# Half-at-a-time accumulation of the attention value projections in PSUM, and a wider schedule for the Mamba-2 heads

A Trainium2 kernel in raw Bass, reviewed for correctness before it was run.

## The reference

~~~python
import math
import jax
import jax.numpy as jnp
from jax import lax
import numpy as np
D_MODEL = 1024
BATCH = 1
SEQ = 512
DEPTH = 1
A_HEADS = 4
A_QK_DIM = 64
A_V_DIM = 128
A_WIDTH = A_HEADS * A_V_DIM
B_WIDTH = 512
B_CONV = 3
C_HEADDIM = 64
C_WIDTH = 512
C_HEADS = C_WIDTH // C_HEADDIM
C_GROUPS = 2
C_HPG = C_HEADS // C_GROUPS
C_STATE = 128
C_CONV = 4
C_CONV_CH = C_WIDTH + 2 * C_GROUPS * C_STATE
DT_MIN = 1e-3
DT_MAX = 1e-1
D_HEADS = 4
D_HEAD_DIM = 128
D_WIDTH = D_HEADS * D_HEAD_DIM
Q_BLOCK = 128
N_BRANCH = 4
BRANCH_WIDTH = 512
CHUNK = 64
D_FF = 2816
FFN_CONV = 3
EPS = 1e-6
NEG = -1e30
SPLITS = (A_HEADS * A_QK_DIM, A_HEADS * A_QK_DIM, A_WIDTH, A_WIDTH, A_HEADS, A_HEADS,
          B_WIDTH, B_WIDTH, B_WIDTH,
          C_WIDTH, C_CONV_CH, C_HEADS,
          D_WIDTH, D_WIDTH, D_WIDTH,
          N_BRANCH * D_MODEL)
P_IN = sum(SPLITS)
SPLIT_POINTS = tuple(int(v) for v in np.cumsum(SPLITS)[:-1])
kernel_name = 'hybrid_gated_mlstm_shortconv_ssd_stickbreak'
def rmsnorm(x, g):
    xf = x.astype(jnp.float32)
    y = xf * lax.rsqrt(jnp.mean(xf * xf, axis=-1, keepdims=True) + EPS)
    return (y * g.astype(jnp.float32)).astype(x.dtype)
def causal_dwconv(x, w):
    K = w.shape[0]
    S = x.shape[1]
    xp = jnp.pad(x, ((0, 0), (K - 1, 0), (0, 0)))
    out = xp[:, 0:S] * w[0]
    for j in range(1, K):
        out = out + xp[:, j:j + S] * w[j]
    return out
def to_chunks(t):
    Bn, S = t.shape[0], t.shape[1]
    return jnp.moveaxis(t.reshape(Bn, S // CHUNK, CHUNK, *t.shape[2:]), 1, 0)
def from_chunks(t):
    nc, Bn, L = t.shape[0], t.shape[1], t.shape[2]
    return jnp.moveaxis(t, 0, 1).reshape(Bn, nc * L, *t.shape[3:])
def mlstm(q, k, v, o, ig, fg, norm_g):
    f32 = jnp.float32
    Bn, S = q.shape[0], q.shape[1]
    q = q.reshape(Bn, S, A_HEADS, A_QK_DIM).astype(f32) * (A_QK_DIM ** -0.5)
    k = k.reshape(Bn, S, A_HEADS, A_QK_DIM).astype(f32)
    v = v.reshape(Bn, S, A_HEADS, A_V_DIM).astype(f32)
    ig = ig.astype(f32)
    lf = jax.nn.log_sigmoid(fg.astype(f32))
    qc = jnp.swapaxes(to_chunks(q), 2, 3)
    kc = jnp.swapaxes(to_chunks(k), 2, 3)
    vc = jnp.swapaxes(to_chunks(v), 2, 3)
    igc = jnp.swapaxes(to_chunks(ig), 2, 3)
    lfc = jnp.swapaxes(to_chunks(lf), 2, 3)
    tri = jnp.tril(jnp.ones((CHUNK, CHUNK), dtype=bool))
    def step(carry, xs):
        C, n, m = carry
        qx, kx, vx, ix, fx = xs
        b = jnp.cumsum(fx, axis=-1)
        logD = jnp.where(tri, b[..., :, None] - b[..., None, :] + ix[..., None, :], NEG)
        inter = b + m[..., None]
        m_t = jnp.maximum(inter, jnp.max(logD, axis=-1))
        Dm = jnp.exp(logD - m_t[..., None])
        inter_s = jnp.exp(inter - m_t)
        Sm = jnp.einsum('bhtk,bhsk->bhts', qx, kx) * Dm
        num = jnp.einsum('bhts,bhsv->bhtv', Sm, vx) + inter_s[..., None] * jnp.einsum('bhtk,bhkv->bhtv', qx, C)
        den = jnp.sum(Sm, axis=-1) + inter_s * jnp.einsum('bhtk,bhk->bht', qx, n)
        h = num / jnp.maximum(jnp.abs(den), jnp.exp(-m_t))[..., None]
        bL = b[..., -1]
        logw = bL[..., None] - b + ix
        m_new = jnp.maximum(bL + m, jnp.max(logw, axis=-1))
        w = jnp.exp(logw - m_new[..., None])
        sc = jnp.exp(bL + m - m_new)
        C = sc[..., None, None] * C + jnp.einsum('bhs,bhsk,bhsv->bhkv', w, kx, vx)
        n = sc[..., None] * n + jnp.einsum('bhs,bhsk->bhk', w, kx)
        return (C, n, m_new), h
    init = (jnp.zeros((Bn, A_HEADS, A_QK_DIM, A_V_DIM), f32),
            jnp.zeros((Bn, A_HEADS, A_QK_DIM), f32),
            jnp.zeros((Bn, A_HEADS), f32))
    _, h = lax.scan(step, init, (qc, kc, vc, igc, lfc))
    h = from_chunks(jnp.swapaxes(h, 2, 3))
    h = h * lax.rsqrt(jnp.mean(h * h, axis=-1, keepdims=True) + EPS)
    h = h.reshape(Bn, S, A_WIDTH) * norm_g.astype(f32)
    return (jax.nn.sigmoid(o.astype(f32)) * h).astype(o.dtype)
def short_conv_mixer(bg, cg, xb, conv_w):
    return bg * causal_dwconv(cg * xb, conv_w)
def ssd_scan(x, dt, A, Bm, Cm):
    f32 = jnp.float32
    Bn = x.shape[0]
    tri = jnp.tril(jnp.ones((CHUNK, CHUNK), dtype=bool))
    def step(h, xs):
        xx, dd, bb, cc = xs
        a = jnp.cumsum(dd * A, axis=1)
        seg = a[:, :, None] - a[:, None, :]
        Ldec = jnp.exp(jnp.where(tri[:, :, None, None], seg, NEG))
        CB = jnp.einsum('btgn,bsgn->btsg', cc, bb)
        y_diag = jnp.einsum('btsg,btsgh,bsgh,bsghp->btghp', CB, Ldec, dd, xx)
        y_off = jnp.einsum('btgn,bghpn->btghp', cc, h) * jnp.exp(a)[..., None]
        a_last = a[:, -1]
        wdec = jnp.exp(a_last[:, None] - a) * dd
        h = h * jnp.exp(a_last)[..., None, None] + jnp.einsum('bsgn,bsgh,bsghp->bghpn', bb, wdec, xx)
        return h, y_diag + y_off
    h0 = jnp.zeros((Bn, C_GROUPS, C_HPG, C_HEADDIM, C_STATE), f32)
    _, y = lax.scan(step, h0, (to_chunks(x), to_chunks(dt), to_chunks(Bm), to_chunks(Cm)))
    return from_chunks(y)
def mamba2_mixer(z, xbc, dt_raw, conv_w, conv_b, dt_bias, a_log, d_skip, norm_g):
    f32 = jnp.float32
    Bn, S = z.shape[0], z.shape[1]
    xbc = jax.nn.silu(causal_dwconv(xbc, conv_w) + conv_b).astype(f32)
    xs = xbc[..., :C_WIDTH].reshape(Bn, S, C_GROUPS, C_HPG, C_HEADDIM)
    Bm = xbc[..., C_WIDTH:C_WIDTH + C_GROUPS * C_STATE].reshape(Bn, S, C_GROUPS, C_STATE)
    Cm = xbc[..., C_WIDTH + C_GROUPS * C_STATE:].reshape(Bn, S, C_GROUPS, C_STATE)
    dt = jax.nn.softplus(dt_raw.astype(f32) + dt_bias.astype(f32)).reshape(Bn, S, C_GROUPS, C_HPG)
    A = -jnp.exp(a_log.astype(f32)).reshape(C_GROUPS, C_HPG)
    y = ssd_scan(xs, dt, A, Bm, Cm)
    y = y + d_skip.astype(f32).reshape(C_GROUPS, C_HPG)[..., None] * xs
    y = y.reshape(Bn, S, C_WIDTH) * jax.nn.silu(z.astype(f32))
    return rmsnorm(y, norm_g).astype(z.dtype)
def stick_breaking_attention(q, k, v):
    f32 = jnp.float32
    Bn, S = q.shape[0], q.shape[1]
    def heads(t):
        return t.reshape(Bn, S, D_HEADS, D_HEAD_DIM).transpose(0, 2, 1, 3).astype(f32)
    qh = heads(q) * (D_HEAD_DIM ** -0.5)
    kh = heads(k)
    vh = heads(v)
    nb = S // Q_BLOCK
    qb = qh.reshape(Bn, D_HEADS, nb, Q_BLOCK, D_HEAD_DIM).transpose(2, 0, 1, 3, 4)
    key_pos = jnp.arange(S)
    def block(args):
        qblk, start = args
        z = jnp.einsum('bhtd,bhsd->bhts', qblk, kh)
        t_pos = start + jnp.arange(Q_BLOCK)
        mask = key_pos[None, :] < t_pos[:, None]
        log_rest = jnp.where(mask, jax.nn.log_sigmoid(-z), 0.0)
        shifted = jnp.concatenate([log_rest[..., 1:], jnp.zeros_like(log_rest[..., :1])], axis=-1)
        R = lax.cumsum(shifted, axis=3, reverse=True)
        A = jnp.where(mask, jnp.exp(jax.nn.log_sigmoid(z) + R), 0.0)
        return jnp.einsum('bhts,bhsd->bhtd', A, vh)
    starts = jnp.arange(nb) * Q_BLOCK
    out = lax.map(block, (qb, starts))
    out = out.transpose(1, 0, 3, 2, 4).reshape(Bn, S, D_WIDTH)
    return out.astype(q.dtype)
def conv_glu_mlp(x, w_up, conv_w, conv_b, w_down):
    h = causal_dwconv(x @ w_up, conv_w) + conv_b
    g, u = jnp.split(h, 2, axis=-1)
    return (jax.nn.silu(g) * u) @ w_down
def setup_inputs(seed: int = 0) -> dict:
    key = jax.random.key(seed)
    ks = jax.random.split(key, 22)
    f32 = jnp.float32
    def nrm(k, shape, scale):
        return jax.random.normal(k, shape, f32) * scale
    def gain(k, shape):
        return 1.0 + 0.1 * jax.random.normal(k, shape, f32)
    dt0 = jnp.exp(jax.random.uniform(ks[9], (DEPTH, C_HEADS), f32, math.log(DT_MIN), math.log(DT_MAX)))
    return {
        'x': nrm(ks[0], (BATCH, SEQ, D_MODEL), 1.0),
        'mix_norm_g': gain(ks[1], (DEPTH, D_MODEL)),
        'w_in': nrm(ks[2], (DEPTH, D_MODEL, P_IN), D_MODEL ** -0.5),
        'a_igate_b': nrm(ks[3], (DEPTH, A_HEADS), 0.1),
        'a_fgate_b': jnp.linspace(3.0, 6.0, A_HEADS, dtype=f32)[None, :] + nrm(ks[4], (DEPTH, A_HEADS), 0.1),
        'a_norm_g': gain(ks[5], (DEPTH, A_WIDTH)),
        'b_conv_w': nrm(ks[6], (DEPTH, B_CONV, B_WIDTH), B_CONV ** -0.5),
        'c_conv_w': nrm(ks[7], (DEPTH, C_CONV, C_CONV_CH), C_CONV ** -0.5),
        'c_conv_b': nrm(ks[8], (DEPTH, C_CONV_CH), 0.02),
        'c_dt_bias': jnp.log(jnp.expm1(dt0)),
        'c_a_log': jnp.log(jax.random.uniform(ks[10], (DEPTH, C_HEADS), f32, 1.0, 16.0)),
        'c_d_skip': gain(ks[11], (DEPTH, C_HEADS)),
        'c_norm_g': gain(ks[12], (DEPTH, C_WIDTH)),
        'w_lift': nrm(ks[13], (DEPTH, N_BRANCH, BRANCH_WIDTH, D_MODEL), BRANCH_WIDTH ** -0.5),
        'w_out': nrm(ks[14], (DEPTH, D_MODEL, D_MODEL), D_MODEL ** -0.5),
        'ffn_norm_g': gain(ks[15], (DEPTH, D_MODEL)),
        'w_up': nrm(ks[16], (DEPTH, D_MODEL, 2 * D_FF), D_MODEL ** -0.5),
        'ffn_conv_w': nrm(ks[17], (DEPTH, FFN_CONV, 2 * D_FF), FFN_CONV ** -0.5),
        'ffn_conv_b': nrm(ks[18], (DEPTH, 2 * D_FF), 0.02),
        'w_down': nrm(ks[19], (DEPTH, D_FF, D_MODEL), D_FF ** -0.5),
        'final_norm_g': gain(ks[20], (D_MODEL,)),
    }
def reference(x, mix_norm_g, w_in, a_igate_b, a_fgate_b, a_norm_g, b_conv_w, c_conv_w, c_conv_b,
              c_dt_bias, c_a_log, c_d_skip, c_norm_g, w_lift, w_out, ffn_norm_g, w_up,
              ffn_conv_w, ffn_conv_b, w_down, final_norm_g):
    Bn, S = x.shape[0], x.shape[1]
    for l in range(DEPTH):
        xn = rmsnorm(x, mix_norm_g[l])
        p = xn @ w_in[l]
        (aq, ak, av, ao, ai, af, bb, bc, bx, cz, cxbc, cdt,
         sq, sk, sv, gates) = jnp.split(p, SPLIT_POINTS, axis=-1)
        ya = mlstm(aq, ak, av, ao, ai + a_igate_b[l], af + a_fgate_b[l], a_norm_g[l])
        yb = short_conv_mixer(bb, bc, bx, b_conv_w[l])
        yc = mamba2_mixer(cz, cxbc, cdt, c_conv_w[l], c_conv_b[l], c_dt_bias[l], c_a_log[l],
                          c_d_skip[l], c_norm_g[l])
        yd = stick_breaking_attention(sq, sk, sv)
        ycat = jnp.stack([ya, yb, yc, yd], axis=2)
        lifted = jnp.einsum('bsie,ied->bsid', ycat, w_lift[l])
        g = jax.nn.sigmoid(gates.reshape(Bn, S, N_BRANCH, D_MODEL))
        merged = jnp.einsum('bsid,bsid->bsd', g, lifted)
        x = x + merged @ w_out[l]
        x = x + conv_glu_mlp(rmsnorm(x, ffn_norm_g[l]), w_up[l], ffn_conv_w[l], ffn_conv_b[l], w_down[l])
    return rmsnorm(x, final_norm_g)
_drawn_inputs = setup_inputs
def setup_inputs(seed=0):
    import zlib
    import numpy as np
    out = dict(_drawn_inputs(seed))
    spreads = {}
    factors = {'a_igate_b': 8.0, 'c_conv_b': 5.022, 'ffn_conv_b': 4.88}
    for name, (base, spread) in spreads.items():
        noise = np.random.default_rng([zlib.crc32(name.encode()), seed]).standard_normal(out[name].shape)
        drawn = base * np.exp(spread * noise) if base else spread * noise
        out[name] = jnp.asarray(drawn.astype(out[name].dtype))
    for name, factor in factors.items():
        out[name] = (out[name] * factor).astype(out[name].dtype)
    return out
~~~

## The kernel before

This version passed the check below.

Parts that the change does not touch are left out, as marked.

~~~python
from contextlib import ExitStack
import numpy as np
import concourse.bass as bass
from concourse import mybir
ALU = mybir.AluOpType
ACT = mybir.ActivationFunctionType
F32 = mybir.dt.float32
F32R = mybir.dt.float32r
P = 128
T = 512
D = 1024
KD = D // P
FF = 2816
NFF = FF // P
NB = T // P
BLK_W = [T - P * j for j in range(NB)]
BLK_O = [sum(BLK_W[:j]) for j in range(NB)]
PACK = sum(BLK_W)
EPS = 1e-6
NEG = -1e30
A_HEADS, C_HEADS, D_HEADS = 4, 8, 4
A_SCALE = 64 ** -0.5
D_SCALE = 128 ** -0.5
U_DQ, U_DK, U_DV = 0, 4, 8
U_SMALL = 12
U_AQ, U_AK, U_AV, U_AO = 13, 15, 17, 21
U_XBC, U_GL_D, U_Z, U_B = 25, 33, 45, 49
U_GL_A, U_GL_B, U_GL_C = 61, 73, 85
U_OUT = 97
U_UP = U_OUT + KD
U_DOWN = U_UP + 2 * NFF
N_STREAM = U_DOWN
DOWN_K = [6, 6, 5, 5]
DOWN_K0 = [0, 6, 12, 17]
N_UNITS = U_DOWN + 4 * KD
RING = 4
GL = {U_GL_D: 0, U_GL_A: 1, U_GL_B: 0, U_GL_C: 1}
D_AT = [12 + 4 * h for h in range(D_HEADS)]
A_AT = [33 + 4 * h for h in range(A_HEADS)]
C_T = 52
C_AT = [C_T + 2 + 2 * h for h in range(C_HEADS)]
C_Y = [C_AT[2 * p + 1] + 1 for p in range(4)]
C_SQ = C_Y[3] + 2
V_MIX, V_FFN, V_FIN, V_AG = 0, 8, 16, 24
V_BCW, V_CCW, V_CCB, V_CNG, V_DSK = 28, 40, 72, 80, 84
V_FCW = 88
N_VEC = V_FCW + 4 * 2 * NFF
def front_tiles():
    made = {}
    for u in range(U_OUT):
        n, who = 1, "dve"
        if u in (U_DV, U_DV + 2, U_AV, U_AV + 2):
            n = 0
        elif u in (U_DV + 1, U_DV + 3, U_AV + 1, U_AV + 3):
            n = 2
        elif U_AO <= u < U_AO + 4 or U_Z <= u < U_Z + 4:
            who = "act"
        for g in GL:
            if g <= u < g + 12:
                n, who = (2, "dve") if (u - g) % 3 == 2 else (1, "act")
        made[u] = (n, who)
    return made
def build(nc, w_stream, w_down, xT, vecs, rowsm, outT):
    made = front_tiles()
    first_tile, order = {}, []
    counts = {"dve": 0, "act": 0}
    for u in range(U_OUT):
        first_tile[u] = len(order)
        n, who = made[u]
        for _ in range(n):
            counts[who] += 1
            order.append((who, counts[who]))
    PEEL = 4
    for u in range(U_OUT, U_UP + PEEL):
        first_tile[u] = len(order)
        counts["dve"] += 1
        order.append(("dve", counts["dve"]))
    TILES0, DVE0 = len(order), counts["dve"]
    bank_of = [o % 3 if 12 <= o < first_tile[U_OUT] else o % 4 for o in range(TILES0)]
    UPS = 2 * NFF - PEEL
    DOWN_READ = DVE0 + UPS
    DOWN_BANK = [(TILES0 + q) % 4 for q in range(2)]
    def gb(o):
        return GB[bank_of[o]]
    ctx = ExitStack()
    base = 16512
    def at(name, shape, dt, offset):
        return nc.alloc_sbuf_tensor_at(name, shape, dt, offset=offset)
    class Map:
        def __init__(self, offset):
            self.at = offset
        def put(self, name, shape, dt=F32):
            size = 4 * int(np.prod(shape[1:]))
            t = at(name, shape, dt, self.at)
            self.at += (size + 31) // 32 * 32
            return t
    m = Map(base)
    raw = m.put("raw", [P, RING, 1024])
    w_hi = m.put("w_hi", [P, RING, 1024], F32R)
    w_lo = m.put("w_lo", [P, RING, 1024], F32R)
    xn_hi = m.put("xn_hi", [P, KD, T], F32R)
    xn_lo = m.put("xn_lo", [P, KD, T], F32R)
    ones = m.put("ones", [P, P])
    ident = m.put("ident", [P, P])
# ... lines 105 to 112 left out
    END_CONST = m.at
# ... lines 114 to 166 left out
    x1 = at("x1", [P, KD, T], F32, C0 + 5 * 4 * T)
    assert C0 + 5 * 4 * T >= G0 + 4 * T * (8 + NFF + 2) and Y1 >= C0 + 13 * 4 * T
    x_n2 = at("x_n2", [P, KD, T], F32, A0)
    assert G0 + 4 * T * (8 + 2) <= A0 and A0 + 4 * T * KD <= C0
    x2 = at("x2", [P, KD, T], F32, base + 3 * RING * 4096)
    GB = [ctx.enter_context(nc.psum_tensor(f"gb{i}", [P, T], F32)) for i in range(4)]
    X = [ctx.enter_context(nc.psum_tensor(f"xb{i}", [P, T], F32)) for i in range(4)]
    scr = nc.dram_tensor("scr_rows", [8, T], F32).ap()
    scr_x = nc.dram_tensor("scr_x", [P, KD, T], F32).ap()
    scr_a = nc.dram_tensor("scr_a", [8, PACK], F32).ap()
    names = """raw0 raw1 raw2 raw3 x0 x1 x2 x3 x4 x5 x6 x7 vec_loaded built filled masks
        hi_ready lo_ready unit_done psum_read_dve psum_read_act act_own dve_own
        xg_hi xg_ready n1_sqr n1_acc n1_sum n1_rstd n1_xn n1_hi xn_ready
        merged_put merged_hi merged_ready
# ... lines 181 to 188 left out
    S = {n: ctx.enter_context(nc.semaphore(n)) for n in names}
    block = ctx.enter_context(nc.Block())
    FIN_POOL = (2, 5, 7)
    FIN_DVE = (0, 1, 3, 4, 6)
    def gain(v, k):
        return vec[:, v + k:v + k + 1]
    def mg(k):
        return (y_hi0[:, k, :], y_lo0[:, k, :]) if k < 4 else (xn_hi[:, k, :], xn_lo[:, k, :])
    def x1g(k):
        return (xn_hi[:, k, :], xn_lo[:, k, :]) if k < 4 else (y_hi1[:, k - 4, :], y_lo1[:, k - 4, :])
    def merged_at(s):
        return {U_GL_C + 4: (0, 1), U_GL_C + 7: (2, 3), U_OUT - 1: (4, 5), U_OUT: (6, 7)}.get(s, ())
    N2_AT = {1: (0, 1, 2), 2: (3, 4, 5), 3: (6, 7)}
    def blk(j):
        return slice(BLK_O[j], BLK_O[j] + BLK_W[j])
    def diag(j):
        return slice(BLK_O[j], BLK_O[j] + P)
    @block.sync
    def _(sp):
# ... lines 208 to 223 left out
        for k in range(KD):
            if k in FIN_POOL:
                sp.wait_ge(S["o_fin_pool"], FIN_POOL.index(k) + 1)
            else:
                sp.wait_ge(S["o_fin"], FIN_DVE.index(k) + 1)
            sp.dma_start(outT[:, k, :], x2[:, k, :]).then_inc(S["out_stored"], 16)
        sp.wait_ge(S["out_stored"], 16 * KD)
    @block.gpsimd
    def _(pool):
# ... lines 233 to 237 left out
        for k in range(KD):
            pool.wait_ge(S["n1_sqr"], k + 1)
            sq = (nmb, enb)[k % 2]
            if k == 0:
                ins = pool.tensor_copy(stg[:, 0, :], sq[:])
            else:
                ins = pool.tensor_tensor(stg[:, 0, :], stg[:, 0, :], sq[:], ALU.add)
            ins.then_inc(S["n1_acc"], 1)
# ... lines 246 to 257 left out
        pool.affine_select(out=causal[:], in_=causal[:], compare_op=ALU.is_ge, fill=0.0, base=0,
                           pattern=[[1, P]], channel_multiplier=-1).then_inc(S["masks"], 1)
        pool.wait_ge(S["unit_done"], U_DV)
        pool.memset(negm[:], 0.0).then_inc(S["filled"], 1)
        pool.memset(g_x[:], 0.0).then_inc(S["masks"], 1)
# ... lines 263 to 279 left out
        for h in range(A_HEADS):
            if h:
                pool.wait_ge(S["a_arg"], 4 * h)
            pool.dma_start(nmb[:], scr[h:h + 1, :].to_broadcast([P, T])).then_inc(S["a_nm"], 16)
            if h:
                pool.wait_ge(S["a_h"], h)
            pool.dma_start(enb[:], scr[4 + h:5 + h, :].to_broadcast([P, T])).then_inc(S["a_en"], 16)
        for h in range(C_HEADS):
            if h:
                pool.wait_ge(S["c_arg"], 4 * h)
            else:
                pool.wait_ge(S["a_y"], 2 * A_HEADS)
            pool.dma_start(abc[:], scr_a[h:h + 1, :].to_broadcast([P, PACK])).then_inc(S["c_abc"], 16)
        pool.wait_ge(S["c_lo"], 4)
        pool.dma_start(x1[:], xT).then_inc(S["x_again"], 16)
        pool.wait_ge(S["psum_read_dve"], DVE0 - PEEL)
        pool.dma_start(scr_x, x1[:]).then_inc(S["x1_out"], 16)
        pool.wait_ge(S["n2_rstd"], 1)
        for k in range(KD):
            pool.tensor_tensor(x_n2[:, k, :], x1[:, k, :], f_rs[:], ALU.mult).then_inc(S["n2_xn"], 1)
        pool.wait_ge(S["x1_out"], 16)
        pool.wait_ge(S["unit_done"], U_DOWN)
        pool.dma_start(x2[:], scr_x).then_inc(S["x1_back"], 16)
        pool.wait_ge(S["o_rstd"], 1)
        for k in FIN_POOL:
            pool.tensor_tensor(x2[:, k, :], x2[:, k, :], f_rs[:], ALU.mult).then_inc(S["o_fin_pool"], 1)
    @block.tensor
    def _(pe):
        def gemm(out, r, c0, rhs, ks, kk0=0, kstep=1, first=True, last_=True):
            for n, k in enumerate(ks):
                lo, hi = c0 + n * P, c0 + n * P + P
                for q, (w, x) in enumerate(((w_hi, 0), (w_hi, 1), (w_lo, 0))):
                    ins = pe.matmul(out, w[:, r, lo:hi], rhs(k)[x], start=(first and n == 0 and q == 0),
                                    stop=(last_ and n == len(ks) - 1 and q == 2))
            return ins
        def xn(k):
            return xn_hi[:, k, :], xn_lo[:, k, :]
        def xg(k):
            return y_hi[k // 4][:, k % 4, :], y_lo[k // 4][:, k % 4, :]
        def bank_free(o):
            before = [p for p in range(o) if bank_of[p] == bank_of[o]]
            if before:
                who, n = order[before[-1]]
                pe.wait_ge(S[f"psum_read_{who}"], n)
        def unit(u):
            o = first_tile[u]
            n = made[u][0]
            pe.wait_ge(S["lo_ready"], u + 1)
            if n == 0:
                return
            for q in range(n):
                bank_free(o + q)
            if U_DV < u < U_DV + 4 or U_AV < u < U_AV + 4:
                for tb in range(NB):
                    out = gb(o + tb // 2)[:, 256 * (tb % 2):256 * (tb % 2) + 256]
                    for k in range(KD):
                        r = (u - 1 + k // 4) % RING
                        c = (k % 4) * 256
                        for q, (x, w) in enumerate(((xn_hi, w_hi), (xn_lo, w_hi), (xn_hi, w_lo))):
                            ins = pe.matmul(out, x[:, k, tb * P:tb * P + P], w[:, r, c:c + 256],
                                            start=(k == 0 and q == 0), stop=(k == KD - 1 and q == 2))
                ins.then_inc(S["unit_done"], 2)
                return
            gl = [g for g in GL if g <= u < g + 12]
            if gl and (u - gl[0]) % 3 == 2:
                s = GL[gl[0]]
                def yk(k):
                    return y_hi[s][:, k, :], y_lo[s][:, k, :]
                for q in range(2):
                    ins = gemm(gb(o + q)[:, :], u % RING, q * T, yk, range(4))
            elif u == U_SMALL:
                for k in range(KD):
                    for q, (w, x) in enumerate(((w_hi, 0), (w_hi, 1), (w_lo, 0))):
                        ins = pe.matmul(gb(o)[0:96, :], w[:, u % RING, 96 * k:96 * k + 96], xn(k)[x],
                                        start=(k == 0 and q == 0), stop=(k == KD - 1 and q == 2))
            else:
                ins = gemm(gb(o)[:, :], u % RING, 0, xg if u < U_DV else xn, range(KD))
            ins.then_inc(S["unit_done"], 1)
        for k in range(KD):
            pe.wait_ge(S["xg_ready"], k + 1)
            for u in (0, 1):
                if k == 0:
                    pe.wait_ge(S["lo_ready"], u + 1)
                ins = gemm(GB[u][:, :], u, k * P, xg, [k], first=(k == 0), last_=(k == KD - 1))
        ins.then_inc(S["unit_done"], 2)
        pe.wait_ge(S["n1_acc"], KD)
        pe.wait_ge(S["built"], 3)
        pe.matmul(X[0][:, :], ones[:], stg[:, 0, :], start=True, stop=True).then_inc(S["n1_sum"], 1)
        for u in range(U_OUT):
            for gfirst, need, cnt in ((U_GL_D, "d_lo", 4), (U_GL_A, "a_lo", 4), (U_GL_B, "b_lo", 4),
                                      (U_GL_C, "c_lo", 4)):
                if u == gfirst + 2:
                    pe.wait_ge(S[need], cnt)
            if u == U_DV:
                pe.wait_ge(S["xn_ready"], KD)
            if u >= 2:
                unit(u)
            if u == 22:
                pe.wait_ge(S["g_rows"], 1)
                pe.wait_ge(S["d_lo"], 2)
                for j in range(NB):
                    ins = pe.transpose(GB[3][:, j * P:j * P + P], g_row[:, j * P:j * P + P], ident[:])
                ins.then_inc(S["g_trans"], 1)
            if u in D_AT:
                h = D_AT.index(u)
                if h == 0:
                    pe.wait_ge(S["psum_read_dve"], order[first_tile[U_SMALL] - 1][1])
                else:
                    pe.wait_ge(S["d_expo"], h)
                for j in range(NB):
                    ins = pe.matmul(X[j][:, 0:BLK_W[j]], dk[:, h, j * P:j * P + P], dq[:, h, j * P:T],
                                    start=True, stop=True)
                    ins.then_inc(S["d_scores"], 1)
            if u - 3 in D_AT:
# ... lines 394 to 396 left out
                for j in range(NB):
                    for jj in range(j, NB):
                        ins = pe.matmul(X[j][:, P * (jj - j):BLK_W[j]], (tri if jj == j else ones)[:],
                                        t1[:, blk(jj)], start=(jj == j), stop=(jj == NB - 1),
                                        skip_group_check=True)
                    ins.then_inc(S["d_suffix"], 1)
            if u - 5 in D_AT:
# ... lines 404 to 409 left out
                for j in range(NB):
                    ins = pe.matmul(GB[3][:, j * P:T], dv[:, j, h * P:h * P + P], t1[:, blk(j)],
                                    start=(j == 0), stop=(j == NB - 1), skip_group_check=True)
                ins.then_inc(S["d_out"], 1)
            if u in A_AT:
                h = A_AT.index(u)
                if h == 0:
                    pe.wait_ge(S["d_expo"], 4)
                    pe.wait_ge(S["psum_read_dve"], order[first_tile[U_AO] - 1][1])
                else:
                    pe.wait_ge(S["a_h"], h)
                for j in range(NB):
                    ins = pe.matmul(X[j][:, 0:BLK_W[j]], ak[:, h // 2, j * P:j * P + P],
                                    aq[:, h, j * P:T], start=True, stop=True)
                    ins.then_inc(S["a_scores"], 1)
            if u - 2 in A_AT:
                h = A_AT.index(u - 2)
                pe.wait_ge(S["a_w"], h + 1)
                for j in range(NB):
                    pe.matmul(X[0][:, j * P:T], av[:, j, h * P:h * P + P], t0[:, blk(j)], start=(j == 0),
                              stop=(j == NB - 1), skip_group_check=True)
                pe.wait_ge(S["a_wsum"], h + 1)
                ins = pe.matmul(X[1][:, :], ones[:], stg[:, 0, :], start=True, stop=True)
                ins.then_inc(S["a_numden"], 1)
            if u - 4 in A_AT:
                h = A_AT.index(u - 4)
                pe.wait_ge(S["a_sq"], h + 1)
                if h == 0:
                    pe.wait_ge(S["d_lo"], 4)
                else:
                    pe.wait_ge(S["a_rstd"], h)
                pe.matmul(GB[3][:, :], ones[:], t1[:, T:2 * T], start=True, stop=True).then_inc(S["a_sum"], 1)
            if u == C_T:
                pe.wait_ge(S["z_made"], 8)
                pe.wait_ge(S["a_h"], 4)
                for b in range(NB):
                    for c in range(4):
                        ins = pe.transpose(X[b][:, c * P:c * P + P], xbc[:, c, b * P:b * P + P], ident[:])
                    ins.then_inc(S["c_trans"], 1)
            if u in (C_T + 1, C_Y[1] + 1):
                g = 0 if u == C_T + 1 else 1
                if g == 0:
                    pe.wait_ge(S["c_xdt"], 4)
                else:
                    pe.wait_ge(S["c_z"], 2)
                for j in range(NB):
                    ins = pe.matmul(X[j][:, 0:BLK_W[j]], xbc[:, 4 + g, j * P:j * P + P], xbc[:, 6 + g, j * P:T],
                                    start=True, stop=True)
                    ins.then_inc(S["c_cb"], 1)
            if u in C_Y:
                p = C_Y.index(u)
                pe.wait_ge(S["c_w"], 2 * p + 2)
                if p >= 2:
                    pe.wait_ge(S["c_z"], p - 1)
                for j in range(NB):
                    for q, tt in enumerate((t0, t1)):
                        h = 2 * p + q
                        ins = pe.matmul(X[p % 2][64 * q:64 * q + 64, j * P:T], xdt[:, j, h * 64:h * 64 + 64],
                                        tt[:, blk(j)], start=(j == 0), stop=(j == NB - 1), skip_group_check=True)
                ins.then_inc(S["c_y"], 1)
            if u == C_SQ + 1:
                pe.wait_ge(S["c_acc"], 1)
                pe.wait_ge(S["a_rstd"], 4)
                pe.matmul(GB[3][:, :], ones[:], t0[:, 0:T], start=True, stop=True).then_inc(S["c_sum"], 1)
        for u in range(U_OUT, U_UP):
            pe.wait_ge(S["lo_ready"], u + 1)
            bank_free(first_tile[u])
            for k in range(KD):
                if u == U_OUT:
                    pe.wait_ge(S["merged_ready"], k + 1)
                ins = gemm(gb(first_tile[u])[:, :], u % RING, k * P, mg, [k], first=(k == 0), last_=(k == KD - 1))
            ins.then_inc(S["unit_done"], 1)
        for u in range(U_UP, U_UP + PEEL):
            pe.wait_ge(S["lo_ready"], u + 1)
            bank_free(first_tile[u])
            for k in range(KD):
                if u == U_UP:
                    pe.wait_ge(S["wo_xg_ready"], k + 1)
                    if k == KD - 1:
                        pe.wait_ge(S["wo_acc"], KD)
                        pe.matmul(X[0][:, :], ones[:], f_ac[:], start=True, stop=True).then_inc(S["n2_sum"], 1)
                ins = gemm(gb(first_tile[u])[:, :], u % RING, k * P, x1g, [k], first=(k == 0), last_=(k == KD - 1))
            ins.then_inc(S["unit_done"], 1)
        with pe.Fori(0, UPS // 4) as i:
            for q in range(4):
                pe.wait_ge(S["lo_ready"], U_UP + PEEL + 4 * i + q + 1)
                pe.wait_ge(S["psum_read_dve"], DVE0 - 3 + 4 * i + q)
                for k in range(KD):
                    if q == 0:
                        pe.wait_ge(S["n2_ready"], k + 1)
                    ins = gemm(GB[(TILES0 + q) % 4][:, :], (U_UP + q) % RING, k * P, mg, [k], first=(k == 0),
                               last_=(k == KD - 1))
                ins.then_inc(S["unit_done"], 1)
        def hk(k):
            return h_hi[:, k, :], h_lo[:, k, :]
        with pe.Fori(0, KD // 2) as i:
            for t in range(2):
                for q in range(4):
# ... lines 508 to 512 left out
                    gemm(GB[DOWN_BANK[t]][:, :], (U_DOWN + q) % RING, 0, hk, range(DOWN_K0[q], DOWN_K0[q] + DOWN_K[q]),
                         first=(q == 0), last_=(q == 3)).then_inc(S["unit_done"], 1)
        pe.wait_ge(S["o_acc"], KD)
        pe.matmul(X[0][:, :], ones[:], f_ac[:], start=True, stop=True).then_inc(S["o_sum"], 1)
    @block.scalar
    def _(act):
        own = [0]
        EXP_LN, SIGMOID, SILU = "natural_log_exp_and_others", "sigmoid_and_others", "silu_and_others"
# ... lines 521 to 529 left out
        def hi(u, r, rep, n=1024):
            act.wait_ge(S[f"raw{r}"], 16 * rep + 16)
            act.activation(w_hi[:, r, 0:n], raw[:, r, 0:n], ACT.Copy).then_inc(S["hi_ready"], 1)
        def rstd(out, summed, n):
            table(EXP_LN)
            link(act.activation(out, summed, ACT.Ln, bias=cst[:, 1:2], scale=1.0 / n))
            return act.activation(out, out, ACT.Exp, scale=-0.5)
        table(EXP_LN)
        act.wait_ge(S["vec_loaded"], 32)
# ... lines 539 to 550 left out
        def evac(u):
            if made[u][0] == 0:
                return
            o = first_tile[u]
            ps = gb(o)
            if U_AO <= u < U_AO + 4:
                table(SIGMOID)
# ... lines 558 to 563 left out
            elif U_XBC <= u < U_XBC + 8:
                c = u - U_XBC
                if c == 0:
                    act.wait_ge(S["a_out"], 16)
                    act.wait_ge(S["psum_read_dve"], order[first_tile[U_DV]][1])
                if c >= 2:
                    act.wait_ge(S["z_made"], c - 1)
# ... lines 571 to 575 left out
            for g in GL:
                if g <= u < g + 12 and (u - g) % 3 < 2:
                    n = list(GL).index(g) * 4 + (u - g) // 3
                    if n == 0:
# ... lines 580 to 587 left out
        for u in range(U_OUT):
            act.wait_ge(S["unit_done"], u + 1)
            hi(u + RING, u % RING, (u + RING) // RING)
            evac(u)
            s = u + 1
            if 2 <= u < 2 + KD // 2:
                for k in (2 * u - 4, 2 * u - 3):
                    act.wait_ge(S["n1_xn"], k + 1)
                    act.activation(xn_hi[:, k, :], x_in[:, k, :], ACT.Identity, scale=gain(V_MIX, k))\
                        .then_inc(S["n1_hi"], 1)
            if s - 5 in D_AT:
# ... lines 599 to 642 left out
            if s - 6 in A_AT:
                h = A_AT.index(s - 6)
                act.wait_ge(S["a_y"], 2 * h + 2)
                act.activation(y_hi[1][:, h, :], t1[:, 0:T], ACT.Copy).then_inc(S["a_hi"], 1)
            if U_B <= s - 1 < U_B + 12 and (s - 1 - U_B) % 3 == 2:
                c = (s - 1 - U_B) // 3
                act.wait_ge(S["psum_read_dve"], order[first_tile[U_B + 3 * c + 2]][1])
                if c == 0:
                    act.wait_ge(S["unit_done"], U_GL_D + 12)
                act.activation(y_hi[0][:, c, :], stg[:, 1, :], ACT.Copy).then_inc(S["b_hi"], 1)
            if s in C_AT:
                h = C_AT.index(s)
                table(EXP_LN)
                tt = (t0, t1)[h % 2]
                act.wait_ge(S["c_arg"], 4 * (h + 1))
                act.activation(tt[:], tt[:], ACT.Exp).then_inc(S["c_dec"], 1)
            if s == C_SQ:
                act.wait_ge(S["c_y"], C_HEADS // 2)
                act.wait_ge(S["c_fin"], 4)
                for c in range(4):
# ... lines 663 to 668 left out
            if s == C_SQ + 4:
                act.wait_ge(S["unit_done"], U_GL_A + 12)
                for c in range(4):
                    act.wait_ge(S["c_fin"], 5 + c)
# ... lines 673 to 676 left out
        for k in range(KD):
            u = U_OUT + k
            act.wait_ge(S["unit_done"], u + 1)
            hi(u + RING, u % RING, (u + RING) // RING)
            act.wait_ge(S["psum_read_dve"], order[first_tile[u]][1])
# ... lines 682 to 685 left out
        for q in range(PEEL):
            u = U_UP + q
            side, half = q % 2, q // 2
            if q:
                act.wait_ge(S["unit_done"], u + 1)
                hi(u + RING, u % RING, (u + RING) // RING)
            else:
                table(EXP_LN)
                act.wait_ge(S["n2_sum"], 1)
                rstd(f_rs[:], X[0][:, :], D).then_inc(S["n2_rstd"], 1)
                act.wait_ge(S["unit_done"], u + 1)
                hi(u + RING, u % RING, (u + RING) // RING)
                table(SILU)
            if q:
                for k in N2_AT[q]:
                    act.wait_ge(S["n2_xn"], k + 1)
                    if k == 4:
                        act.wait_ge(S["unit_done"], U_UP)
                    act.activation(mg(k)[0], x_n2[:, k, :], ACT.Identity, scale=gain(V_FFN, k))\
                        .then_inc(S["n2_hi"], 1)
            act.wait_ge(S["psum_read_dve"], order[first_tile[u]][1])
            act.activation(f_cv[:, half, side, :], f_sq[:], ACT.Identity, bias=fcw[:, q, 3:4],
                           scale=fcw[:, q, 2:3]).then_inc(S["f_tap"], 1)
            if side == 1:
                act.wait_ge(S["f_conv"], q)
                act.activation(f_si[:], f_cv[:, half, 0, :], ACT.Silu).then_inc(S["f_silu"], 1)
                act.wait_ge(S["f_h"], half + 1)
                act.activation(h_hi[:, half, :], f_cv[:, half, 1, :], ACT.Copy).then_inc(S["f_hi"], 1)
        def hi_loop(u, r, i, n=1024):
            act.wait_ge(S["unit_done"], u + 1)
            hi(0, r, i, n)
        with act.Fori(0, UPS // 4) as i:
            for q in range(4):
                side, half = q % 2, q // 2
                hi_loop(U_UP + PEEL + 4 * i + q, (U_UP + q) % RING, (U_UP + PEEL + q + RING) // RING + i)
                tile, pair = PEEL + 4 * i + q, PEEL // 2 + 2 * i + half
                act.activation(f_cv[:, half, side, :], GB[(TILES0 + q) % 4][:, :], ACT.Identity,
                               bias=fcw[:, tile, 3:4], scale=fcw[:, tile, 2:3]).then_inc(S["f_tap"], 1)
                if side == 1:
                    act.wait_ge(S["psum_read_dve"], DVE0 + 4 * i + q)
                    act.activation(f_si[:], f_cv[:, half, 0, :], ACT.Silu).then_inc(S["f_silu"], 1)
                    act.wait_ge(S["f_h"], pair + 1)
                    act.activation(h_hi[:, pair, :], f_cv[:, half, 1, :], ACT.Copy).then_inc(S["f_hi"], 1)
        def down(i, t, more=True):
            for q in range(4):
                if more or t == 0:
                    hi_loop(U_DOWN + 8 * i + 4 * t + q, (U_DOWN + q) % RING,
                            (U_DOWN + q + RING) // RING + 2 * i + t, DOWN_K[q] * P)
# ... lines 734 to 747 left out
    def _(dve):
# ... lines 749 to 753 left out
        def lo(u, r, n=1024):
            dve.wait_ge(S["hi_ready"], u + 1)
            dve.tensor_tensor(w_lo[:, r, 0:n], raw[:, r, 0:n], w_hi[:, r, 0:n].bitcast(F32), ALU.subtract)\
                .then_inc(S["lo_ready"], 1)
        def split_lo(out, x, high):
            return dve.tensor_tensor(out, x, high.bitcast(F32), ALU.subtract)
        def split_gain(out, x, v, k, high):
            return dve.scalar_tensor_tensor(out=out, in0=x, scalar=gain(v, k), in1=high.bitcast(F32),
                                            op0=ALU.mult, op1=ALU.subtract)
        dve.wait_ge(S["vec_loaded"], 32)
# ... lines 764 to 769 left out
        def evac(u):
            n = made[u][0]
            if n == 0:
                return
            o = first_tile[u]
            ps = gb(o)
            def read(ins):
                ins.then_inc(S["psum_read_dve"], 1)
            if u < U_DK:
                if u == 0:
                    dve.wait_ge(S["n1_rstd"], 1)
                read(dve.scalar_tensor_tensor(out=dq[:, u, :], in0=ps[:, :], scalar=D_SCALE, in1=stg[:, 1, :],
                                              op0=ALU.mult, op1=ALU.mult))
            elif u < U_DV:
                read(dve.tensor_tensor(dk[:, u - U_DK, :], ps[:, :], stg[:, 1, :], ALU.mult))
            elif u < U_DV + 4 or U_AV <= u < U_AV + 4:
                dst, c = (dv, (u - U_DV) // 2) if u < U_DV + 4 else (av, (u - U_AV) // 2)
                for q in range(2):
                    read(dve.tensor_copy(dst[:, 2 * q:2 * q + 2, 256 * c:256 * c + 256],
                                         gb(o + q)[:, :].rearrange("p (b c) -> p b c", b=2)))
            elif u == U_SMALL:
                dve.wait_ge(S["masks"], 5)
# ... lines 792 to 795 left out
            elif U_AQ <= u < U_AK:
# ... lines 797 to 801 left out
                read(ins)
            elif U_AK <= u < U_AV:
                read(dve.tensor_copy(ak[:, u - U_AK, :], ps[:, :]))
            elif U_XBC <= u < U_XBC + 8:
# ... lines 806 to 816 left out
            elif U_B <= u < U_B + 12:
# ... lines 818 to 822 left out
                elif what == 1:
# ... lines 824 to 831 left out
                    for back in (1, 2):
                        link(dve.scalar_tensor_tensor(out=stg[:, 1, back:T], in0=stg[:, 0, 0:T - back],
                                                      scalar=vec[:, tap + 2 - back:tap + 3 - back],
                                                      in1=stg[:, 1, back:T], op0=ALU.mult, op1=ALU.add))
                else:
                    read(dve.tensor_tensor(stg[:, 1, :], ps[:, :], stg[:, 1, :], ALU.mult))
            for g in GL:
                if g <= u < g + 12 and (u - g) % 3 == 2:
                    b = list(GL).index(g)
                    t = (u - g) // 3
                    for q in range(2):
                        k = 2 * t + q
                        dve.wait_ge(S["psum_read_act"], order[o - 2 + q][1])
                        gt = gate[:, q, :]
                        ps = gb(o + q)
                        if b == 0:
                            dve.tensor_tensor(merged[:, k, :], ps[:, :], gt, ALU.mult)\
                                .then_inc(S["psum_read_dve"], 1)
                        else:
                            dve.tensor_tensor(gt, ps[:, :], gt, ALU.mult).then_inc(S["psum_read_dve"], 1)
                            dve.wait_ge(S["psum_read_dve"], order[o + q][1])
# ... lines 853 to 856 left out
        for u in range(U_OUT):
# ... lines 858 to 860 left out
            if 2 <= u < 2 + KD // 2:
                for k in (2 * u - 4, 2 * u - 3):
                    dve.wait_ge(S["n1_hi"], k + 1)
                    split_gain(xn_lo[:, k, :], x_in[:, k, :], V_MIX, k, xn_hi[:, k, :]).then_inc(S["xn_ready"], 1)
            if s - 1 in D_AT:
                h = D_AT.index(s - 1)
# ... lines 867 to 916 left out
            if s in A_AT:
                h = A_AT.index(s)
                dve.wait_ge(S["a_nm"], 16 * (h + 1))
                if h:
                    dve.wait_ge(S["a_numden"], h)
                else:
                    dve.wait_ge(S["d_weights"], 4)
                for j in range(NB):
# ... lines 925 to 944 left out
            if s - 3 in A_AT:
# ... lines 946 to 948 left out
                if h:
                    dve.wait_ge(S["a_lo"], h)
                else:
                    dve.wait_ge(S["d_out"], 4)
                link(dve.scalar_tensor_tensor(out=t1[:, T:2 * T], in0=X[1][:, :], scalar=-1.0, in1=enb[:],
# ... lines 954 to 965 left out
            if s - 6 in A_AT:
                h = A_AT.index(s - 6)
                dve.wait_ge(S["a_hi"], h + 1)
                split_lo(y_lo[1][:, h, :], t1[:, 0:T], y_hi[1][:, h, :]).then_inc(S["a_lo"], 1)
            if U_B <= s - 1 < U_B + 12 and (s - 1 - U_B) % 3 == 2:
                c = (s - 1 - U_B) // 3
                dve.wait_ge(S["b_hi"], c + 1)
                split_lo(y_lo[0][:, c, :], stg[:, 1, :], y_hi[0][:, c, :]).then_inc(S["b_lo"], 1)
            if s - 1 == C_T:
                dve.wait_ge(S["a_lo"], 4)
                for b in range(NB):
                    dve.wait_ge(S["c_trans"], b + 1)
                    dve.tensor_tensor(xdt[:, b, :].rearrange("p (h c) -> p h c", h=C_HEADS),
                                      X[b][:, :].rearrange("p (h c) -> p h c", h=C_HEADS),
                                      colT[:, b, 32:40].unsqueeze(2).to_broadcast([P, C_HEADS, 64]),
                                      ALU.mult).then_inc(S["c_xdt"], 1)
            if s - 1 in (C_T + 1, C_Y[1] + 1):
                g = 0 if s - 1 == C_T + 1 else 1
                for j in range(NB):
                    dve.wait_ge(S["c_cb"], NB * g + j + 1)
                    dve.tensor_tensor(cbm[:, diag(j)], X[j][:, 0:P], causal[:], ALU.mult).then_inc(S["c_cbm"], 1)
                    if j < NB - 1:
                        dve.tensor_copy(cbm[:, BLK_O[j] + P:BLK_O[j] + BLK_W[j]], X[j][:, P:BLK_W[j]])\
                            .then_inc(S["dve_own"], 1)
                        own[0] += 1
            if s in C_AT:
                h = C_AT.index(s)
                tt = (t0, t1)[h % 2]
                dve.wait_ge(S["c_abc"], 16 * (h + 1))
                if h >= 2:
                    dve.wait_ge(S["c_y"], h // 2)
                for j in range(NB):
                    dve.tensor_scalar(tt[:, blk(j)], abc[:, blk(j)], colT[:, j, 64 + h:65 + h], 0.0,
                                      ALU.subtract, ALU.min).then_inc(S["c_arg"], 1)
            if s - 1 in C_AT:
                h = C_AT.index(s - 1)
                tt = (t0, t1)[h % 2]
                dve.wait_ge(S["c_dec"], h + 1)
                dve.wait_ge(S["dve_own"], own[0])
                dve.wait_ge(S["c_cbm"], NB * (h // 4 + 1))
                dve.tensor_tensor(tt[:], tt[:], cbm[:], ALU.mult).then_inc(S["c_w"], 1)
            if s - 1 in C_Y:
                p = C_Y.index(s - 1)
                dve.wait_ge(S["c_y"], p + 1)
                xs = xbc[:, p, :]
# ... lines 1011 to 1039 left out
        for k in range(KD):
            u = U_OUT + k
            dve.wait_ge(S["unit_done"], u + 1)
            dve.tensor_tensor(x1[:, k, :], gb(first_tile[u])[:, :], x1[:, k, :], ALU.add)\
                .then_inc(S["psum_read_dve"], 1)
# ... lines 1045 to 1051 left out
        for q in range(PEEL):
# ... lines 1053 to 1061 left out
            else:
                dve.wait_ge(S["f_conv"], q)
            dve.tensor_tensor(f_sq[:], gb(first_tile[u])[:, :], f_rs[:], ALU.mult).then_inc(S["psum_read_dve"], 1)
            dve.wait_ge(S["psum_read_dve"], order[first_tile[u]][1])
            dve.wait_ge(S["f_tap"], q + 1)
# ... lines 1067 to 1072 left out
            if side == 1:
                dve.wait_ge(S["f_conv"], q + 1)
                dve.wait_ge(S["f_silu"], half + 1)
                dve.tensor_tensor(w, w, f_si[:], ALU.mult).then_inc(S["f_h"], 1)
                dve.wait_ge(S["f_hi"], half + 1)
                split_lo(h_lo[:, half, :], w, h_hi[:, half, :]).then_inc(S["f_lo"], 1)
        dve.wait_ge(S["x1_out"], 16)
        with dve.Fori(0, UPS // 4) as i:
# ... lines 1081 to 1099 left out
        dve.wait_ge(S["x1_back"], 16)
        def down(i, t, more=True):
            k = 2 * i + t
            for q in range(4):
                if more or t == 0:
                    lo(U_DOWN + RING + 4 * k + q, (U_DOWN + q) % RING, DOWN_K[q] * P)
            dve.wait_ge(S["unit_done"], U_DOWN + 4 * k + 4)
            dve.tensor_tensor(x2[:, k, :], GB[DOWN_BANK[t]][:, :], x2[:, k, :], ALU.add)\
                .then_inc(S["psum_read_dve"], 1)
# ... lines 1109 to 1187 left out
def kernel(**inputs):
# ... lines 1189 to 1192 left out
    aps = [nc.dram_tensor(n, a.shape, mybir.dt.from_np(a.dtype), kind="ExternalInput").ap()
           for n, a in arrays.items()]
    out = nc.dram_tensor("outT", (P, KD, T), F32, kind="ExternalOutput").ap()
# ... lines 1196 to 1200 left out
~~~

## The change

Each value projection of branches A and D arrives as two pairs of weight units, one unit of each pair per half of the contraction. The change starts multiplying as soon as the first unit of a pair is ready and keeps the partial sums of the four token blocks in two PSUM banks until the second unit finishes them, so each ring slot is released after its own unit. It also spaces the Mamba-2 heads over five units per pair, with the output matmul two units after the second head, so the tensor engine waits less on the scalar and vector engines.

~~~diff
--- before.py
+++ after.py
@@ -37,10 +37,10 @@
 GL = {U_GL_D: 0, U_GL_A: 1, U_GL_B: 0, U_GL_C: 1}
 D_AT = [12 + 4 * h for h in range(D_HEADS)]
 A_AT = [33 + 4 * h for h in range(A_HEADS)]
 C_T = 52
-C_AT = [C_T + 2 + 2 * h for h in range(C_HEADS)]
-C_Y = [C_AT[2 * p + 1] + 1 for p in range(4)]
+C_AT = [C_T + 2 + 5 * (h // 2) + 2 * (h % 2) for h in range(C_HEADS)]
+C_Y = [C_AT[2 * p + 1] + 2 for p in range(4)]
 C_SQ = C_Y[3] + 2
 V_MIX, V_FFN, V_FIN, V_AG = 0, 8, 16, 24
 V_BCW, V_CCW, V_CCB, V_CNG, V_DSK = 28, 40, 72, 80, 84
 V_FCW = 88
@@ -324,23 +324,24 @@
         def unit(u):
             o = first_tile[u]
             n = made[u][0]
             pe.wait_ge(S["lo_ready"], u + 1)
-            if n == 0:
+            if U_DV <= u < U_DV + 4 or U_AV <= u < U_AV + 4:
+                half = (u - (U_DV if u < U_DV + 4 else U_AV)) % 2
+                for tb in range(NB):
+                    if half == 0 and tb % 2 == 0:
+                        bank_free(o + tb // 2)
+                    out = gb(o + tb // 2)[:, 256 * (tb % 2):256 * (tb % 2) + 256]
+                    for k in range(4):
+                        c = k * 256
+                        for q, (x, w) in enumerate(((xn_hi, w_hi), (xn_lo, w_hi), (xn_hi, w_lo))):
+                            ins = pe.matmul(out, x[:, 4 * half + k, tb * P:tb * P + P], w[:, u % RING, c:c + 256],
+                                            start=(half == 0 and k == 0 and q == 0),
+                                            stop=(half == 1 and k == 3 and q == 2), skip_group_check=True)
+                ins.then_inc(S["unit_done"], 1)
                 return
             for q in range(n):
                 bank_free(o + q)
-            if U_DV < u < U_DV + 4 or U_AV < u < U_AV + 4:
-                for tb in range(NB):
-                    out = gb(o + tb // 2)[:, 256 * (tb % 2):256 * (tb % 2) + 256]
-                    for k in range(KD):
-                        r = (u - 1 + k // 4) % RING
-                        c = (k % 4) * 256
-                        for q, (x, w) in enumerate(((xn_hi, w_hi), (xn_lo, w_hi), (xn_hi, w_lo))):
-                            ins = pe.matmul(out, x[:, k, tb * P:tb * P + P], w[:, r, c:c + 256],
-                                            start=(k == 0 and q == 0), stop=(k == KD - 1 and q == 2))
-                ins.then_inc(S["unit_done"], 2)
-                return
             gl = [g for g in GL if g <= u < g + 12]
             if gl and (u - gl[0]) % 3 == 2:
                 s = GL[gl[0]]
                 def yk(k):
~~~

## The check

The check is the build for the chip, then a run in the instruction-level simulator with its race detector on. The run must end, and the outputs must be finite and agree with the reference within bounds. The ways it can end:

A. it passes
B. a data race: two accesses to the same memory (SBUF, PSUM or DRAM) that nothing orders, a PSUM bank conflict among them
C. a semaphore race: a wait that different increments can meet, or an increment or clear that is not ordered with a wait and can change what the wait sees
D. deadlock or hang: instructions wait on each other for ever, whether the build finds the cycle, the simulator stops, or the run times out
E. NaN or inf turns up in an output or on the way
F. wrong values: finite, but they differ from the reference by more than the check allows
G. a read of memory that was never written or still holds another tile's data, or an access out of bounds
H. the build refuses the kernel: no space, an operand or instruction that the hardware rules do not allow, or a check of the builder such as low-precision accumulation
I. the chip stops the program with an error

## The review, before the run

**PSUM accumulation of the V units (least trusted).** `U_DV=8`, so `first_tile[8]=first_tile[9]=8`. Tiles 8 and 9 sit in GB[0] and GB[1]. Each bank holds two token blocks of 256 fp32 columns: tb 0 and 1 in GB[0], tb 2 and 3 in GB[1]. The new start flag is `start=(half == 0 and k == 0 and q == 0)`, raised once per `tb`, so twice per bank.

The Trainium skill's "PSUM — Partial Sum Buffer" page says a starting matmul clears the written bits over the whole 2 KiB bank on every quadrant it writes. It clears the bits, not the data. The trace for GB[0] is:

- Unit 8, tb=0: start, then 11 accumulating matmuls. Columns 0:256 hold the sum over k=0..3, bits set.
- Unit 8, tb=1: start clears the bits of all 512 columns, then sets only 256:512. Columns 0:256 keep their data with bits clear.
- Unit 9, tb=0: `4*half+k=4`, q=0, start is False. The bits of 0:256 are clear, so this matmul overwrites the partial sum. The remaining 11 add to it. The result covers only k=4..7.
- Unit 9, tb=1: bits are set, so the full sum results.

GB[1] behaves the same way: tb=2 loses k=0..3 and tb=3 is right. The pairs (10,11), (17,18) and (19,20) repeat this. `dv` and `av` are therefore missing half of their contraction for token blocks 0 and 2, in every head.

The old code ran all eight k for one tb before the next start, so a cleared bit never mattered. `skip_group_check=True` silences the check on open groups but does not change the bits. The values stay finite and are wrong by the size of V itself, which enters both attention branches and the output. A tight fp32-split comparison cannot absorb that.

The other open accumulations do not have this fault. `d_out` and the A numerator start only at j=0 over the whole width. `c_y` starts twice in one bank, but on partitions 0–63 and 64–127, which are different quadrants.

**Slices and weights.** Slot `u % RING` with `4*half+k` reproduces the old `(u-1+k//4) % RING`. `half` is 0 at 8, 10, 17 and 19. Safe.

**unit_done and the ring.** Each pair gave 0+2 and now gives 1+1, so the running total is still u+1. `hi(u + RING, ...)` rewrites the slot after unit u, which is now its only reader. Safe.

**bank_free.** It runs in the first half before each bank's first write. Tile 17 waits for tile 14, 18 for 15, 19 for 16, 20 for 17. Tile 17 is read in `evac(18)`, which needs unit 18, already issued before unit 19. No cycle. The second half keeps the same banks, and `evac` reads them only for the second unit of a pair. The D work between the halves uses X and GB[3], while tiles from 12 up use GB[0..2]. Safe.

**Earlier release of DVE and ACT at u=17 and 19.** D head 3 already runs with one increment per unit, so the visible D stages likely do not depend on the old pairing. No race seen.

**Mamba-2 schedule.** `C_AT` = 54, 56, 59, 61, 64, 66, 69, 71; `C_Y` = 58, 63, 68, 73; `C_SQ` = 75.
- `c_y` p waits `c_w` 2p+2, produced in DVE iterations 56, 61, 66 and 71, before each C_Y.
- `c_arg` for head 4 in iteration 63 needs `c_y` 2, issued at PE u=63.
- The second CB at u=64 needs `c_z` 2 from DVE iteration 63.
- Head 4 still multiplies after `cbm` is rewritten, both in iteration 64.
- The ACT step at `C_SQ + 4` = 79 precedes the `c_lo` wait at u=87.

Counts are unchanged and no cycle appears.

**Build and uninitialised reads.** Shapes, dtypes and allocations are unchanged, and all columns are written before `evac`. No NaN source.

Chances: A 6, B 3, C 1, D 3, E 1, F 82, G 1, H 2, I 1.

Forecast: F.

## The result

The version gave wrong values.

~~~text
output 0 (1, 512, 1024): relative error 1.971e-01 (under 2e-2 is asked for); farthest at (0, 347, 584): -0.9641268253326416 for -2.368046760559082
~~~

## The repair

A later version passed the same check. Against the failing version:

~~~diff
--- before.py
+++ after.py
@@ -329,19 +329,19 @@
                 half = (u - (U_DV if u < U_DV + 4 else U_AV)) % 2
                 for tb in range(NB):
                     if half == 0 and tb % 2 == 0:
                         bank_free(o + tb // 2)
                     out = gb(o + tb // 2)[:, 256 * (tb % 2):256 * (tb % 2) + 256]
                     for k in range(4):
                         c = k * 256
                         for q, (x, w) in enumerate(((xn_hi, w_hi), (xn_lo, w_hi), (xn_hi, w_lo))):
                             ins = pe.matmul(out, x[:, 4 * half + k, tb * P:tb * P + P], w[:, u % RING, c:c + 256],
-                                            start=(half == 0 and k == 0 and q == 0),
+                                            start=(half == 0 and k == 0 and q == 0 and tb % 2 == 0),
                                             stop=(half == 1 and k == 3 and q == 2), skip_group_check=True)
                 ins.then_inc(S["unit_done"], 1)
                 return
             for q in range(n):
                 bank_free(o + q)
             gl = [g for g in GL if g <= u < g + 12]
             if gl and (u - gl[0]) % 3 == 2:
                 s = GL[gl[0]]
                 def yk(k):
~~~

## Why

**The fault.** Each value projection of branches A and D arrives as two pairs of units, one pair per 256 output columns, and each pair writes two PSUM banks. `out = gb(o + tb // 2)[:, 256 * (tb % 2):256 * (tb % 2) + 256]` puts token blocks 0 and 1 in one bank and 2 and 3 in the next. The new loop runs all four blocks for the first half of the contraction, and the second unit continues the same sums.

The start flag was `start=(half == 0 and k == 0 and q == 0)`. It is raised once per block, so twice per bank. As the Trainium skill's "PSUM — Partial Sum Buffer" page states, a starting matmul clears the written bits of the whole 2 KiB bank on the quadrants it writes. The data stay. A later matmul without the flag overwrites where a bit is clear and adds where it is set.

For the pair at units 8 and 9, first bank:

1. Unit 8, block 0: 12 matmuls (4 k times 3 products) leave the sum over k = 0..3 in columns 0:256, bits set.
2. Unit 8, block 1: its start clears all 512 columns' bits and sets only 256:512 again. Columns 0:256 keep a sum that no longer counts as written.
3. Unit 9, block 0: the first matmul, without start, overwrites that sum. The other 11 add to it, so only k = 4..7 survives.
4. Unit 9, block 1: its bits are set, so all 24 matmuls count.

Block 2 loses its half to block 3 in the same way, and the pairs (10, 11), (17, 18) and (19, 20) repeat the pattern. Eight of the sixteen block results in `dv` and `av` lack half their contraction. They stay finite, so the tool reports a relative error of 1.971e-01 against 2e-2. The farthest element is at token 347, in block 2. That fits, but the attention branches also carry the damage to later tokens, so the location alone proves nothing.

The earlier version was safe with the same two starts per bank. It finished all eight k of one block before the next block started, so a cleared bit was never consulted.

**The repair.** It changes one line, adding `and tb % 2 == 0`. Only the first block in a bank now starts. Its start clears the whole bank, so block 1's first matmul finds clear bits and overwrites whatever the bank held before. No further start occurs in that bank within the pair, so the second unit adds to both blocks. The sums are right again, so this cures the fault rather than silencing a check.

**Lines with no part in it.** The repair leaves `skip_group_check=True`, the moved `bank_free`, the single `unit_done` increment per unit and the new `C_AT` and `C_Y` in place, and that version passes. `skip_group_check=True` does not change the written bits.

**Not settled.** No intermediate values of `dv` or `av` are shown, so the loss per block is derived, not observed. Whether the group check would have rejected the failing line without `skip_group_check=True` was not run.

## On a chip

The fault would do harm on a trn2 chip as well: token blocks 0 and 2 of `dv` and `av` would lose half their sums with no error raised. This rests on the skill page on PSUM, which reports as measured that a second starting matmul in a bank and quadrant makes the first group's next matmul overwrite its partial sum. This kernel was not run on a chip.

## The review in hindsight

The review was right in both letter and cause. The deciding step was to count starts per bank instead of per output slice ("raised once per `tb`, so twice per bank") and then follow the written bits through four stages, of which the third reads "this matmul overwrites the partial sum". It also explained why the old order had tolerated the same two starts, and why `c_y`, with two starts in one bank on different quadrants, is safe. The one-line repair confirms the account.

There are two small flaws. The section on earlier release looks only at u=17 and u=19, but the same earlier `unit_done` increment occurs at u=8 and u=10, where unit 8 used to add nothing and unit 9 added 2. It also closes the point with a general remark about D heads, not with a list of the stages that move. The passing repair, which keeps these increments, shows that no failure of the check came from there.

The review also called the comparison "tight" before any bound was known. The bound turned out to be 2e-2, about a tenth of the error.

## What to carry to other kernels

When a loop is reordered so that several accumulation groups stay open in one PSUM bank, count the start flags per bank and quadrant, not per column range. On trn2, while such groups are open together, a start after the first matmul issued in that bank and quadrant makes an open group lose its partial sum. Later groups in disjoint columns rely on the cleared bits to overwrite on their first write, so check that the one start covers every quadrant they write and that no matmul has set the bits of their columns since.

Code that was correct when each group ran to its end before the next began can break when the groups are interleaved, with the same flags and slices. Treat an added `skip_group_check=True` as a reason to trace the written bits by hand.
